# A change to a kernel

A Trainium2 kernel in raw Bass. Each change is traced through the code before it is run; then its result is given, and at the end why.

## The inputs

From the reference program:

~~~python
D_MODEL = 2048
BATCH = 1
SEQ = 256
DEPTH = 2
HEAD_DIM = 128
DN_HEADS = 6
DN_CONV = 4
DN_CHUNK = 64
POOL_WINDOWS = (2, 4, 8, 16)
POOL_GROUPS = 4
POOL_GROUP_DIM = 128
SWA_HEADS = 6
SWA_KV_HEADS = 2
SWA_WINDOW = 128
SWA_BLOCK = 128
ROPE_THETA = 10000.0
D_FF = 5632
FFN_CONV = 3
NORM_EPS = 1e-6
DN_W = DN_HEADS * HEAD_DIM
POOL_W = POOL_GROUPS * POOL_GROUP_DIM
SWA_W = SWA_HEADS * HEAD_DIM
SWA_KV_W = SWA_KV_HEADS * HEAD_DIM
MIX_W = DN_W + POOL_W + SWA_W
IN_SIZES = (3 * DN_W, DN_W, DN_HEADS, DN_HEADS, POOL_W, SWA_W, SWA_KV_W, SWA_KV_W)
IN_W = int(sum(IN_SIZES))
IN_OFFSETS = tuple(int(v) for v in np.cumsum(IN_SIZES)[:-1])
kernel_name = "hybrid_parallel_heads_deltanet_pool_swa"
_drawn_inputs = setup_inputs
def setup_inputs(seed: int = 0) -> dict:
    key = jax.random.key(seed)
    ks = jax.random.split(key, 24)
    f32 = jnp.float32
    def nrm(k, shape, scale):
        return jax.random.normal(k, shape, f32) * scale
    def gain(k, shape):
        return 1.0 + 0.02 * jax.random.normal(k, shape, f32)
    x = jax.random.normal(ks[0], (BATCH, SEQ, D_MODEL), f32)
    offs = jax.random.randint(ks[1], (BATCH, 1), 0, 1024)
    positions = (offs + jnp.arange(SEQ)[None, :]).astype(jnp.int32)
    dt = jnp.exp(jax.random.uniform(ks[2], (DEPTH, DN_HEADS), f32, math.log(1e-3), math.log(1e-1)))
    return {
        "x": x,
        "positions": positions,
        "norm_mix_pre": gain(ks[3], (DEPTH, D_MODEL)),
        "w_in": nrm(ks[4], (DEPTH, D_MODEL, IN_W), D_MODEL ** -0.5),
        "dn_conv_w": nrm(ks[5], (DEPTH, DN_CONV, 3 * DN_W), DN_CONV ** -0.5),
        "dn_a_log": jnp.log(jax.random.uniform(ks[6], (DEPTH, DN_HEADS), f32, 1.0, 16.0)),
        "dn_dt_bias": dt + jnp.log(-jnp.expm1(-dt)),
        "dn_norm_w": gain(ks[7], (DEPTH, HEAD_DIM)),
        "pool_w": nrm(ks[8], (DEPTH, POOL_GROUPS, POOL_GROUP_DIM, POOL_GROUP_DIM), POOL_GROUP_DIM ** -0.5),
        "pool_scale": gain(ks[9], (DEPTH, POOL_W)),
        "swa_sinks": nrm(ks[10], (DEPTH, SWA_HEADS), 1.0),
        "w_out": nrm(ks[11], (DEPTH, MIX_W, D_MODEL), MIX_W ** -0.5),
        "norm_mix_post": gain(ks[12], (DEPTH, D_MODEL)),
        "norm_ffn_pre": gain(ks[13], (DEPTH, D_MODEL)),
        "ffn_w_up": nrm(ks[14], (DEPTH, D_MODEL, 2 * D_FF), D_MODEL ** -0.5),
        "ffn_conv_w": nrm(ks[15], (DEPTH, FFN_CONV, 2 * D_FF), FFN_CONV ** -0.5),
        "ffn_conv_b": nrm(ks[16], (DEPTH, 2 * D_FF), 0.01),
        "ffn_w_down": nrm(ks[17], (DEPTH, D_FF, D_MODEL), D_FF ** -0.5),
        "norm_ffn_post": gain(ks[18], (DEPTH, D_MODEL)),
    }
def setup_inputs(seed=0):
    import zlib
    import numpy as np
    out = dict(_drawn_inputs(seed))
    spreads = {}
    factors = {'dn_norm_w': 3.948, 'pool_scale': 3.342, 'ffn_conv_b': 4.825, 'norm_ffn_post': 3.385}
    for name, (base, spread) in spreads.items():
        noise = np.random.default_rng([zlib.crc32(name.encode()), seed]).standard_normal(out[name].shape)
        drawn = base * np.exp(spread * noise) if base else spread * noise
        out[name] = jnp.asarray(drawn.astype(out[name].dtype))
    for name, factor in factors.items():
        out[name] = (out[name] * factor).astype(out[name].dtype)
    return out
~~~

## The kernel

This version passes the check below. Parts that the changes do not touch are left out, as marked.

~~~python
from contextlib import ExitStack
import concourse.bass as bass
import itertools
import numpy as np
from concourse import mybir
F32 = mybir.dt.float32
F32R = mybir.dt.float32r
I32 = mybir.dt.int32
ALU = mybir.AluOpType
ACT = mybir.ActivationFunctionType
AX = mybir.AxisListType
P = 128
D = 2048
T = 256
# ... lines 15 to 19 left out
DN_TILES = 3 * DN_H
# ... lines 21 to 25 left out
SWA_H, SWA_KV = 6, 2
REP = SWA_H // SWA_KV
# ... lines 28 to 38 left out
COL_SV = COL_SK + SWA_KV * HD
# ... lines 40 to 46 left out
HEAD = [(COL_SK, 40), (COL_SV, 42), (COL_SQ, 0), (COL_SQ + 256, 2), (COL_SQ + 512, 4)]
# ... lines 48 to 50 left out
OUT_ROWS = [10, 12, 14, 0, 2, 6, 8, 4]
# ... lines 52 to 55 left out
            + [(kind, x) for x in range(EARLY) for kind in (("k0", "k1") if x < SOON else ("k0", "k1", "c3"))]
            + [(kind, x) for x in range(EARLY, 8) for kind in ("k0", "k1", "c2", "c3")])
LAST = ((0, 0), (0, 1), (0, 2), (1, 0), (1, 1), (0, 3), (1, 2), (1, 3))
X_REST = {12: 5, 14: 6, 16: 7}
X_FREE = [2, 2, 2, 2, 3]
X_ACT = {6: 0, 7: 1, 8: 2, 9: 3, 10: 4}
X_DVE = {5: 0, 6: 1, 7: 2, 8: 3, 9: 4}
BANKS = (((2, 3, 0, 4), (6, 7, 1, 5)), ((1, 5, 0, 2), (6, 7, 3, 4)))
TURNED = tuple([(a, 0), (b, 0)] + [(bank, n) for bank in rest for n in range(2)]
               for a, b, rest in ((1, 0, (5, 6, 7, 3, 4, 6, 7)), (0, 4, (3, 6, 7, 1, 5, 6, 7))))
ALL_PLACES = {n: n for n in range(16)}
FILL_SWA = dict(scores=8, turned=4, out=4)
FILL_FULL = dict(turned=8, normed=2, products=2, n_turned=1, residual=(1, 1, 1, 1, 1), step=(1, 1, 1, 1, 2), uw=2,
                 states=(0.5, 0.5, 0.5, 0.5), steps=(0.5, 0.5, 0.5), out=2.5, end=0)
FILL_LAST = dict(turned=7, normed=2, products=2, n_turned=1, residual=(1, 1, 1, 1, 1), step=(1, 1, 1, 1, 1), uw=2,
# ... lines 71 to 82 stand in the diff
R_FC = R_ONE
R_FB = R_FC + FFN_TAPS * 2 * FT
R_ALL = R_FB + 2 * FT
FROWS = R_ALL - R_ONE
C_ID, C_U, C_LS, C_BD = 0, P, 2 * P, 3 * P
C_SWA = 4 * P
C_COR = C_SWA + 3 * P
C_INVF = C_COR + NPOOL * 16
C_SGN = C_INVF + 1
C_ALL = C_SGN + 1
def constants():
    c = np.zeros((P, C_ALL), np.float32)
    i, j = np.arange(P)[:, None], np.arange(P)[None, :]
    same = (i // CH) == (j // CH)
# ... lines 97 to 110 left out
def trunk(nc, a, out):
    with ExitStack() as ctx:
# ... lines 113 to 115 left out
        def sem(name):
            if name not in used:
                used[name] = ctx.enter_context(nc.semaphore(name))
            return used[name]
# ... lines 120 to 130 left out
        scr = sb("scratch", [P, 18, 512])
        const = sb("const", [P, C_ALL])
        cos_t = sb("cos_t", [P, T])
# ... lines 134 to 139 left out
        gate_g = sb("gate_g", [P, 7, 4])
# ... lines 141 to 148 left out
        ps = ctx.enter_context(nc.psum_tensor("ps", [P, 8, 512], F32))
# ... lines 150 to 153 left out
        inv_pair = inv_rms[:].unsqueeze(1).broadcast_to([P, 2, T])
        h_tok = scr[:, 0:8, :].rearrange("p a (b n) -> p (a b n)", b=1).rearrange("p (t d) -> p t d", t=TT)
        w_post = scr[:, 8:12, :]
        squares = scr[:, 12:16, :]
        y_ab = scr[:, 16:18, :].rearrange("p a (b n) -> p a b n", b=2)
        half = scr[:, 0:2, :].rearrange("p a (b n) -> p a b n", b=2)
        summed = scr[:, 2:4, :].rearrange("p a (b n) -> p a b n", b=2)
        (q_s, k_s, v_s, z_s, attn, _, _, kbeg, kdec, vb, pw, resid, u_m, e1, e2, vs, gb, eg_row) = (
            scr[:, i, :] for i in range(18))
        inv, o_m, low_m = v_s, e1, e1
        v_new, state = vs[:, 0:256], vs[:, 256:512]
        wq = scr[:, 5:7, :].rearrange("p a (m n) -> p (a m) n", m=2).rearrange("p m (c n) -> p m c n", c=4)
        w_of, qd_of = wq[:, :, 0:4:3, :], wq[:, :, 1:3, :]
        RESID_BANKS, STEP_BANKS = (3, 2), (6, 5)
        def chunk(ap, c):
            return mats(ap)[CH * c:CH * (c + 1), :, CH * c:CH * (c + 1)]
        def places(i, c):
            n = (5 - 2 * c) * CH
            flat_scr = scr[:, :, :].rearrange("p a n -> p (a n)")[:, i * 512 + CH * c:i * 512 + CH * c + 2 * n]
            return flat_scr.rearrange("p (h b n) -> p h b n", h=2, n=CH)[:, :, 0:3:2, :]
        def halves(ap):
# ... lines 175 to 181 stand in the diff
        rows2 = act_t[:, T_DN + 1:T_DN + 4, :].rearrange("p a n -> p (a n)").rearrange("p (l b n) -> p l b n", l=DEPTH, b=3)
        flat = act_t[:, T_QKV:T_Z, :].rearrange("p a n -> p (a n)")
        win = [flat[:, i * NPOOL * (T + 16):(i + 1) * NPOOL * (T + 16)].rearrange("p (g n) -> p g n", g=NPOOL)
               for i in range(2)]
        def mats(ap):
            return ap.rearrange("p (m n) -> p m n", m=4)
        def over(vec4):
            return vec4.unsqueeze(2).broadcast_to([P, 4, P])
        w_in = a["w_in"].rearrange("l (k p) n -> l p k n", p=P)
        w_up = a["ffn_w_up"].rearrange("l (k p) n -> l p k n", p=P)
        w_out = a["w_out"].rearrange("l (k p) n -> l p k n", p=P)
        w_down = a["ffn_w_down"].rearrange("l (k p) n -> l p k n", p=P)
        raw_a = raw[:, :, :].rearrange("p s (k n) -> p s k n", n=256)
        raw_b = raw[:, :, :].rearrange("p s (k n) -> p s k n", n=D)
# ... lines 196 to 251 left out
        def gates_act(act, l):
# ... lines 253 to 255 left out
            act.activation(gtmp[:, 1], gtmp[:, 1], ACT.Exp, scale=-1.0)
            act.activation(gtmp[:, 2], ba[:, :, 0:DN_H].rearrange("p t h -> p h t"), ACT.Exp, scale=-1.0)
# ... lines 258 to 266 left out
        def swa_act(act, l, kv, more, last, begin):
            v = l * SWA_KV + kv + 1
            act.wait_ge(sem("v_turned"), v)
            act.activation(v_tok, ps[:, 2, 0:T], ACT.Copy).then_inc(sem("v_tok_ready"), 1)
# ... lines 271 to 281 left out
            for i in range(REP):
                ins = act.activation(prob_t[:, i, :], ps[:, 5 + i, 0:3 * P], ACT.Copy)
# ... lines 284 to 289 left out
        def pool_act(act, l):
            act.wait_ge(sem("pool_mixed"), l + 1)
            for g in range(NPOOL):
                ins = act.activation(act_t[:, T_POOL + g, :], ps[:, 3 + 3 * (g // 2), (g % 2) * T:(g % 2 + 1) * T],
                                     ACT.Copy, scale=par_all[:, l, R_PS + g:R_PS + g + 1])
            ins.then_inc(sem("pool_out"), 1)
        def silu_qkv(act, l, g, ahead=0, parts=(0, 1, 2)):
            bufs = ((0, T_QKV), (1, T_QKV + DN_H), (2, T_QKV + 2 * DN_H))
            hold(act, sem("dn_tapped"), l * 9 + 3 * g + (3 * ahead + parts[-1] + 1))
            for dst, t0 in (bufs[i] for i in parts):
                two = act_t[:, bass.ds(2 * g + (2 * ahead + t0), 2), :].rearrange("p a (t c n) -> p a t c n", t=2, c=2)
                act.activation(places(dst, 0), two[:, :, :, 0, :], ACT.Silu)
                act.activation(places(dst, 1), two[:, :, :, 1, :], ACT.Silu).then_inc(sem("dn_silued"), 1)
        def delta_act(act, l, g, more, begin, ahead, last=False):
            v = l * NG + g + 1
            act.wait_ge(sem("kv_turned"), 2 * v - 1)
            act.wait_ge(sem("o_turned"), v)
            act.activation(e2, ps[:, 3, :], ACT.Square).then_inc(sem("k_squared"), 1)
            for c in range(2):
                act.activation(halves(e1)[:, :, 1 - c, :], halves(q_s)[:, :, c, :],
                               ACT.Square).then_inc(sem("q_squared"), 1)
            act.wait_ge(sem("delta_out"), v)
            hold(act, sem("evacuated"), l * A_PAIRS + 4 * g + (P_GROUP + 4 + 2))
            act.activation(z_s, act_t[:, bass.ds(2 * g + T_Z, 2), :].rearrange("p a n -> p (a n)"),
# ... lines 314 to 319 stand in the diff
            act.activation(e2, e2, ACT.Exp).then_inc(sem("decayed"), 1)
            act.activation(eg_row, ps[:, 2, :], ACT.Exp).then_inc(sem("eg_spread"), 1)
            more(3, 4)
            more(5)
            for k in range(5):
                act.wait_ge(sem("residual"), 5 * v - 4 + k)
                for c in range(2):
                    act.activation(chunk(resid, c), chunk(ps[:, RESID_BANKS[c], :], c),
                                   ACT.Copy).then_inc(sem("resid_copied"), 1)
                if k == 0:
                    begin(0)
# ... lines 331 to 336 stand in the diff
                act.preload_act_table_set("silu_and_others")
            act.wait_ge(sem("attn_ready"), v)
            ahead((0, 1))
            begin(2)
            more(12, 13)
            ahead((2,))
            act.wait_ge(sem("o_done"), v)
            for c in range(2):
                r = slice(CH * (1 - c), CH * (2 - c))
                act.activation(e2[r, :], ps[r, state_bank(c), :], ACT.Square).then_inc(sem("o_squared"), 1)
            for c in range(2):
                r = slice(CH * (1 - c), CH * (2 - c))
                act.activation(o_m[r, :], ps[r, state_bank(c), :], ACT.Copy).then_inc(sem("o_copied"), 1)
            more(14, 15)
        def gate_x_dve(dve, l):
            dve.drain()
            dve.tensor_tensor(gtmp[:, 0], ba[:, :, DN_H:NBA].rearrange("p t h -> p h t"),
                              heads_all[:, l, 1, :].unsqueeze(2).broadcast_to([P, DN_H, TT]), ALU.add)
            dve.drain().then_inc(sem("gate_x"), 1)
        def gates_dve(dve, l):
# ... lines 357 to 359 left out
            dve.tensor_scalar(gtmp[:, 2], gtmp[:, 2], 1.0, None, ALU.add)
            dve.drain()
            dve.tensor_tensor(gtmp[:, 0], gtmp[:, 0], gtmp[:, 1], ALU.add)
            dve.reciprocal(gate[:, 2], gtmp[:, 2])
            dve.drain()
            dve.scalar_tensor_tensor(gate[:, 0], gtmp[:, 0], -1.0,
                                     heads_all[:, l, 0, :].unsqueeze(2).broadcast_to([P, DN_H, TT]), ALU.mult, ALU.mult)
            dve.drain().then_inc(sem("gate_g_ready"), 1)
        def decays_dve(dve, l):
            dve.wait_ge(sem("gate_summed"), l + 1)
            dve.tensor_copy(gate[:, 1].rearrange("p h t -> p (h t)"), ps[:, 7, 0:12])
            dve.drain()
            dve.tensor_tensor(gtmp[:, 3].rearrange("p h t -> p (h t)"), ps[:, 7, 12:24],
                              gate[:, 1].rearrange("p h t -> p (h t)"), ALU.subtract)
            dve.drain().then_inc(sem("gate_sums"), 1)
        def rope_dve(dve, l, kv):
            q3 = act_t[:, T_SQ + 3 * kv:T_SQ + 3 * kv + 3, :]
            k1 = act_t[:, T_SK + kv:T_SK + kv + 1, :]
# ... lines 378 to 389 stand in the diff
            dve.scalar_tensor_tensor(prob, ps[:, 3:6, 0:3 * P], QSCALE,
                                     const[:, C_SWA:C_SWA + 3 * P].unsqueeze(1).broadcast_to([P, REP, 3 * P]),
                                     ALU.mult, ALU.add)
            dve.drain()
            dve.tensor_reduce(soft[:, 0, :, 0], prob[:, :, 0:P], AX.X, ALU.max)
            dve.tensor_reduce(soft[:, 0, :, 1], prob[:, :, P:3 * P], AX.X, ALU.max)
            dve.drain()
            sinks = heads_all[:, l, 2, 3 * kv:3 * kv + 3].unsqueeze(2).broadcast_to([P, REP, 2])
            dve.tensor_tensor(soft[:, 0], soft[:, 0], sinks, ALU.max)
            dve.drain()
            dve.tensor_scalar(soft[:, 1], soft[:, 0], -1.0, None, ALU.mult)
            dve.tensor_tensor(soft[:, 2], sinks, soft[:, 0], ALU.subtract)
            dve.drain().then_inc(sem("max_ready"), 1)
            more(0)
            taps(-1)
            dve.wait_ge(sem("exps_done"), v)
            dve.tensor_tensor(soft[:, 3], soft[:, 3], soft[:, 2], ALU.add)
            dve.drain()
            dve.reciprocal(soft[:, 3], soft[:, 3])
            dve.drain()
            for b, sl in ((0, slice(0, P)), (1, slice(P, 3 * P))):
                n = P * (b + 1)
                dve.tensor_tensor(prob[:, :, sl], prob[:, :, sl],
                                  soft[:, 3, :, b].unsqueeze(2).broadcast_to([P, REP, n]), ALU.mult)
# ... lines 414 to 421 stand in the diff
            dve.tensor_copy(act_t[:, T_SQ + 3 * kv:T_SQ + 3 * kv + 2, :].rearrange("p a n -> p (a n)"), ps[:, 3, :])
            dve.tensor_copy(act_t[:, T_SQ + 3 * kv + 2, :], ps[:, 4, 0:T])
            dve.drain().then_inc(sem("swa_out"), 1)
            more(6, 7)
        def delta_dve(dve, l, g, more, sums, taps, windowed=None):
            v = l * NG + g + 1
            last = windowed is not None
            dve.drain()
            dve.tensor_copy(gate_g[:], gate[:, :, bass.ds(2 * g, 2), :].rearrange("p v h t -> p v (h t)"))
            dve.drain()
            G, GC, BETA, EG, KD = (gate_g[:, i, :] for i in range(5))
            dve.tensor_copy(mats(gb), over(G)).then_inc(sem("g_spread"), 1)
            dve.wait_ge(sem("k_squared"), v)
            dve.tensor_reduce(vec[:, 1, :], mats(e2), AX.X, ALU.add)
            dve.tensor_tensor(vec[:, 6, :], BETA, EG, ALU.mult)
            dve.drain()
# ... lines 438 to 444 stand in the diff
            dve.drain()
            dve.tensor_tensor(vec[:, 6, :], vec[:, 6, :], vec[:, 2, :], ALU.mult)
            dve.scalar_tensor_tensor(vec[:, 10, :], BETA, -1.0, vec[:, 2, :], ALU.mult, ALU.mult)
            dve.drain()
            dve.tensor_tensor(mats(kbeg), mats(ps[:, 3, :]), over(vec[:, 6, :]), ALU.mult)
            dve.wait_ge(sem("kv_turned"), 2 * v)
            dve.tensor_tensor(mats(vb), mats(ps[:, 4, :]), over(vec[:, 7, :]), ALU.mult)
            dve.drain().then_inc(sem("scaled"), 1)
            more(1)
            dve.wait_ge(sem("gc_rows"), v)
            dve.tensor_tensor(mats(gb), mats(ps[:, 2, :]), over(GC), ALU.subtract)
            dve.drain()
            dve.tensor_scalar(e1, gb, 0.0, None, ALU.max)
            dve.tensor_scalar(e2, gb, 0.0, None, ALU.min)
            dve.drain().then_inc(sem("decay_arg"), 1)
            dve.tensor_scalar(vec[:, 4, :], ps[:, 5, 0:4], -2.0 * EPS * HD, EPS * EPS * HD, ALU.mult, ALU.add)
            more(2)
            dve.wait_ge(sem("decayed"), v)
            for m in range(4):
                em = mats(e1)[:, m, :]
                dve.scalar_tensor_tensor(em, em, vec[:, 10, m:m + 1], lower, ALU.mult, ALU.mult)
# ... lines 466 to 469 left out
            dve.tensor_tensor(mats(low_m), ident.unsqueeze(1).broadcast_to([P, 4, P]), mats(pw), ALU.subtract)
            dve.wait_ge(sem("n_turned"), v)
            dve.tensor_tensor(mats(inv), mats(ps[:, 5, :]), ident.unsqueeze(1).broadcast_to([P, 4, P]),
                              ALU.add).then_inc(sem("inv_ready"), 2)
# ... lines 474 to 476 left out
            dve.tensor_tensor(mats(e2), mats(e2), upper.unsqueeze(1).broadcast_to([P, 4, P]), ALU.mult)
# ... lines 478 to 481 left out
                if 1 <= k < DN_TAPS:
                    taps(0, (k,))
                dve.wait_ge(sem("inv_product"), 5 * v - 4 + k)
                for c in range(2):
                    dve.scalar_tensor_tensor(chunk(inv, c), chunk(inv, c), 2.0, chunk(ps[:, STEP_BANKS[c], :], c),
                                             ALU.mult, ALU.subtract).then_inc(sem("inv_ready"), 1)
                dve.drain()
                if k == 0:
                    dve.drain()
                    dve.wait_ge(sem("qk_done"), v)
                    dve.tensor_tensor(attn, ps[:, 7, :], e2, ALU.mult).then_inc(sem("attn_ready"), 1)
                if last and k == 1:
                    sums(1, 1)
            more(9)
# ... lines 496 to 503 stand in the diff
            dve.wait_ge(sem("u_copied"), v)
            for n in range(4):
                t, c = n // 2, n % 2
                for h in range(2):
                    m, b = 2 * h + t, c ^ h
                    r = slice(CH * b, CH * (b + 1))
                    dve.wait_ge(sem("ws_done"), 8 * v - 7 + 2 * n + h)
                    dve.tensor_tensor(v_new[r, h * P:(h + 1) * P], mats(u_m)[r, m, :],
                                      mats(ps[r, state_bank(b), :])[:, m, :],
                                      ALU.subtract).then_inc(sem("v_new_ready"), 1)
                if last and n == 0:
                    more(11)
                if not last and n < 3:
                    taps(2, (1 + n,))
                if not last and n == 3:
                    more(11)
                if n < 3:
                    for h in range(2):
                        dve.wait_ge(sem("state_add"), 6 * v - 5 + 2 * n + h)
                        sh = state[:, h * P:(h + 1) * P]
                        dve.scalar_tensor_tensor(sh, sh, gate_g[:, 5 + (c ^ h), 2 * h + t:2 * h + t + 1],
                                                 ps[:, 3 + 4 * h, 0:P], ALU.mult,
                                                 ALU.add).then_inc(sem("state_ready"), 1)
# ... lines 527 to 531 left out
            dve.tensor_reduce(vec[:, 8, :], mats(e2), AX.X, ALU.add)
            dve.drain()
            dve.scalar_tensor_tensor(vec[:, 8, :], vec[:, 8, :], 1.0 / HD, vec[:, 4, :], ALU.mult, ALU.add)
# ... lines 535 to 538 left out
            dve.tensor_tensor(mats(o_m), mats(o_m), over(vec[:, 9, :]), ALU.mult).then_inc(sem("o_ready"), 1)
# ... lines 540 to 547 left out
                                     ALU.mult, ALU.mult)
            dve.drain().then_inc(sem("delta_out"), 1)
        def gates_pe(pe, l):
            pe.wait_ge(sem("gate_g_ready"), l + 1)
            gm = gate[:, 0].rearrange("p h t -> p (h t)")
            chunk0, chunk1 = (block[:, CH * c:CH * c + 1].broadcast_to([P, P]) for c in range(2))
            for i, w in enumerate((upper, block, chunk0, chunk1)):
                ins = pe.matmul(ps[:, 7, 12 * i:12 * (i + 1)], w, gm, start=True, stop=True)
            ins.then_inc(sem("gate_summed"), 1)
        def swa_pe(pe, l, kv, more):
            v = l * SWA_KV + kv + 1
            pe.wait_ge(sem("swa_out"), v)
            pe.wait_ge(sem("evacuated"), l * A_PAIRS + 5)
            for t in range(TT):
                ins = pe.transpose(ps[:, 2, t * P:(t + 1) * P], act_t[:, T_SV + kv, t * P:(t + 1) * P], ident)
# ... lines 563 to 570 stand in the diff
                hold(pe, sem("gate_exp"), l + 1)
            pe.wait_ge(sem("p_ready"), v)
            for i in range(REP):
                for b in range(3):
                    ins = pe.transpose(ps[:, 5 + i, b * P:(b + 1) * P], prob[:, i, b * P:(b + 1) * P], ident)
            ins.then_inc(sem("p_turned"), 1)
            more(FILL_SWA["turned"])
            pe.wait_ge(sem("v_tok_ready"), v)
            pe.wait_ge(sem("prob_t_ready"), v)
            for i in range(REP):
                bank, c = 3 + i // 2, (i % 2) * T
                pt = prob_t[:, i, :]
                pe.matmul(ps[:, bank, c:c + P], v_tok[:, 0:P], pt[:, 0:P], start=i != 1, stop=True,
                          skip_group_check=True)
                pe.matmul(ps[:, bank, c + P:c + T], v_tok[:, 0:P], pt[:, P:2 * P], start=False, stop=False,
# ... lines 586 to 597 left out
        def delta_pe(pe, l, g, more, fill, tail=None, begin=False):
            def four(bank, w, r):
                w, r = mats(w), mats(r)
# ... lines 601 to 609 left out
            def turn(bank, src):
                for m in range(4):
                    ins = pe.transpose(ps[:, bank, m * P:(m + 1) * P], mats(src)[:, m, :], ident)
                return ins
            v = l * NG + g + 1
            def turn_kv(v):
                for i, src in enumerate((k_s, v_s)):
                    pe.wait_ge(sem("dn_silued"), 4 * v - 2 + i)
                    turn(3 + i, src).then_inc(sem("kv_turned"), 1)
# ... lines 619 to 621 left out
            more(fill["turned"])
            pe.wait_ge(sem("q_squared"), 2 * v)
            for m in range(4):
                pe.matmul(ps[:, 5, m:m + 1], mats(e1)[:, m, :], mhalf[:, 0:1], start=True, stop=True)
            pe.wait_ge(sem("g_spread"), v)
            for m in range(4):
                ins = pe.matmul(ps[:, 2, m * P:(m + 1) * P], mats(gb)[:, m, :], upper, start=True, stop=True)
            ins.then_inc(sem("gc_rows"), 1)
            four(6, k_s, k_s).then_inc(sem("kk_done"), 1)
            pe.wait_ge(sem("delta_out"), v)
            four(7, k_s, q_s).then_inc(sem("qk_done"), 1)
            more(fill["normed"])
            more(fill["products"])
            pe.wait_ge(sem("n_ready"), v)
# ... lines 636 to 641 stand in the diff
                more(fill["residual"][k])
                hold(pe, sem("resid_copied"), 10 * v - 8 + 2 * k)
                chunks(STEP_BANKS, resid, inv).then_inc(sem("inv_product"), 1)
                more(fill["step"][k])
            pe.wait_ge(sem("inv_ready"), 12 * v)
            pe.wait_ge(sem("attn_ready"), v)
            four(7, kbeg, inv).then_inc(sem("w_done"), 1)
            for m in range(4):
                for c in range(2):
                    r = slice(CH * c, CH * (c + 1))
                    ins = pe.matmul(ps[r, 5, m * P:(m + 1) * P], chunk(inv, c)[:, m, :], vb[r, m * P:(m + 1) * P],
# ... lines 653 to 658 stand in the diff
                    return slice(CH * (c ^ h), CH * ((c ^ h) + 1))
                for h in range(2):
                    m, b = 2 * h + t, c ^ h
                    pe.wait_ge(sem("state_ready"), 8 * v - 7 + 2 * n + h)
                    pe.matmul(ps[:, state_bank(b), m * P:(m + 1) * P],
                              wq[:, m, 2 * b:2 * b + 2, :].rearrange("p c n -> p (c n)"),
                              state[:, h * P:(h + 1) * P], start=True, stop=False,
                              skip_group_check=True).then_inc(sem("ws_done"), 1)
                more(fill["states"][n])
                hold(pe, sem("v_new_ready"), 8 * v - 7 + 2 * n + 1)
                if n < 3:
                    for h in range(2):
                        m = 2 * h + t
                        pe.matmul(ps[:, 3 + 4 * h, 0:P], kdec[rows_of(h), m * P:(m + 1) * P],
# ... lines 673 to 693 left out
        def param_loads(l):
# ... lines 695 to 703 left out
            rest = [(rows2[p0:p0 + r1 - r0, l, b, :], src[l, r0:r1, :])
                    for src, r0, r1, b, p0 in ((fc, 0, 128, 0, 0), (fc, 128, 256, 1, 0),
                                               (fc, 256, 264, 2, 0), (fb, 0, 88, 2, 8))]
            rest += [(heads_all[:, l, i, :], a[name][at(l), :].broadcast_to([P, DN_H]))
# ... lines 708 to 710 left out
        def _(sp):
# ... lines 712 to 715 left out
            def first_pair(s):
                dst, src = raw_a[:, 1, 4 * s:4 * s + 4, :], w_in[0, :, 4 * s:4 * s + 4, HEAD[0][0]:HEAD[0][0] + 256]
                if s < 3:
                    sp.dma_start(dst, src).then_inc(sem(f"first_in{s}"), 16)
                else:
                    sp.dma_start(dst, src).then_inc(landed[1], 16)
# ... lines 722 to 724 left out
            def pair(l, q, j, dst, src):
                sp.wait_ge(lo_done, l * SUBS + 8 * j + (4 * q if q < 3 else 4 * q + 4))
                sp.dma_start(dst, src).then_inc(landed[slot(l, q)], 16)
# ... lines 728 to 733 left out
            def post_weights(l, name):
                sp.dma_start(w_post.rearrange("p a n -> p (a n)"),
                             a[name][at(l), :].broadcast_to([P, D])).then_inc(sem("post_w_in"), 16)
            for l in range(DEPTH):
                sp.wait_ge(sem("mixed"), l + 1)
                if l == 0:
# ... lines 740 to 743 left out
                    sp.dma_start(scr[:, 0, 0:T].bitcast(I32),
                                 a["positions"].broadcast_to([P, T])).then_inc(sem("pos_in"), 16)
# ... lines 746 to 760 left out
                for u in range(4 * N_OUT):
# ... lines 762 to 764 left out
                    row, to = OUT_ROWS[xp], raw[:, slot(l, q), p * 1024:(p + 1) * 1024]
                    if kind[0] == "k":
                        row += int(kind[1])
                        sp.dma_start(to, w_out[l, :, row, 0:1024]).then_inc(landed[slot(l, q)], 16)
                    else:
                        c = int(kind[1]) * 512
                        sp.dma_start(to.rearrange("p (k n) -> p k n", k=2),
# ... lines 772 to 789 left out
        def _(pool):
            pool.memset(mhalf[:], -0.5).then_inc(sem("mhalf_set"), 1)
            pool.wait_ge(sem("mhalf_set"), 1)
            def root(dst, src, n, of, value, done):
                pool.wait_ge(sem(of), value)
                pool.tensor_tensor(dst, src, mhalf[:, 0:n], ALU.pow).then_inc(sem(done), 1)
# ... lines 796 to 799 left out
            def windows(l):
# ... lines 801 to 805 left out
                pool.tensor_tensor(win[1][:, :, 17:], tiles[:, :, 1:], tiles[:, :, 0:T - 1], ALU.add)
                pool.tensor_copy(win[1][:, :, 16:17], tiles[:, :, 0:1])
                for i in range(1, NPOOL):
                    src, dst = win[i % 2], win[(i + 1) % 2]
                    pool.drain()
                    pool.tensor_tensor(dst[:, i:, 16:], src[:, i:, 16:], src[:, i:, 16 - 2 ** i:16 + T - 2 ** i],
                                       ALU.add)
# ... lines 813 to 829 left out
        def _(act):
# ... lines 831 to 833 left out
            def hi_part(l, q, j, s):
# ... lines 835 to 838 left out
                act.activation(weight_part(w_hi, q, s), raw_part(l, q, s), ACT.Copy).then_inc(hi_done, 1)
            def tile_half(l, q, j, i):
# ... lines 841 to 843 left out
                act.activation(tile_halves(q, i), ps[:, i, T:2 * T], ACT.Copy).then_inc(sem("tile_half"), 1)
# ... lines 845 to 850 left out
            def gate_hi(l):
                act.wait_ge(sem("gates_in"), 16 * l)
                act.activation(gw_hi[:], gw[:], ACT.Copy).then_inc(hi_done, 4)
            def pre_norm(l, f, col, blocks=range(8), sums=True):
                later = {1: (0, 0), 2: (0, 1), 3: (0, 2), 4: (0, 3), 5: (1, 0), 6: (1, 1)}
                for b in blocks:
                    for k in (2 * b, 2 * b + 1):
                        if k < 2 or k % 2 == 0:
                            act.wait_ge(sem("h_turned"), turned_count(l, f, k))
                        act.activation(h_hi[:, k, :], turned(f, k), ACT.Copy,
                                       scale=par_all[:, l, col + k:col + k + 1]).then_inc(sem("h_hi_done"), 1)
# ... lines 862 to 888 left out
            def x_hi(l, q, j, k, subs=None):
                act.wait_ge(sub_used, l * SUBS + 8 * j + (4 * q if subs is None else subs + 4))
                act.activation(h_hi[:, 2 * (q % 2):2 * (q % 2) + 2, :], act_t[:, bass.ds(k, 2), :],
                               ACT.Copy).then_inc(sem("x_hi_done"), 1)
            def out_x_hi(l, xp):
                act.activation(h_hi[:, 2 * xp:2 * xp + 2, :], act_t[:, OUT_TILES[xp]:OUT_TILES[xp] + 2, :],
                               ACT.Copy).then_inc(sem("x_hi_done"), 1)
# ... lines 896 to 904 left out
            for l in range(DEPTH):
                if l == 0:
                    for s in range(4):
# ... lines 908 to 911 left out
                        act.activation(w_hi[:, own(1, s), :], raw[:, 1, s * 1024:(s + 1) * 1024],
                                       ACT.Copy).then_inc(hi_done, 1)
# ... lines 914 to 917 left out
                    act.activation(gw_hi[:], gw[:], ACT.Copy).then_inc(sem("first_gw_hi"), 1)
# ... lines 919 to 923 left out
                for q in range(2, P_GROUP + 1):
# ... lines 925 to 928 left out
                    if q == 2:
                        act.wait_ge(sub_used, sub_count(l, 0))
                        act.activation(gate_half[0:NBA, :], ps[0:NBA, GATE_BANK, T:2 * T],
                                       ACT.Copy).then_inc(sem("gate_half"), 1)
                    if l == 0 and q == 3:
                        act.wait_ge(sem("angle_ready"), 1)
                        act.activation(sin_t[:], scr[:, 1, 0:T], ACT.Sin).then_inc(sem("sined"), 1)
                        act.activation(cos_t[:], scr[:, 1, 0:T], ACT.Sin, scale=0.5).then_inc(sem("sined"), 1)
# ... lines 937 to 941 left out
                    def more(*places):
                        for n in places:
                            hi_part(l, q + (n + 4) // 4, j, n % 4)
                            if n in halves_at:
                                pair, i = halves_at[n]
                                tile_half(l, q + pair, j, i)
                    return more
                def conv_begin(q, tile, count):
                    act.wait_ge(sem("conv_scaled"), l * 9 + count)
                    for i in range(2):
                        ins = act.activation(act_t[:, bass.ds(tile + (T_QKV + i), 1), :].rearrange("p a n -> p (a n)"),
                                             scaled[:, q % 2, i, :], ACT.Copy,
                                             scale=par_all[:, l, bass.ds(tile + (R_DNC + 3 * DN_TILES + i), 1)])
                    ins.then_inc(sem("conv_begun"), 1)
                for kv in range(SWA_KV):
                    q = P_GROUP + 2 * kv
                    def begin(i):
                        if 0 <= 2 * kv + i < 3:
                            conv_begin(q + i, DN_H * (2 * kv + i), 2 * kv + i + 1)
                    def first_silu():
                        if kv + 1 == SWA_KV:
                            act.preload_act_table_set("silu_and_others")
                            act.wait_ge(sem("swa_out"), l * SWA_KV + SWA_KV + 1)
                            silu_qkv(act, l, 0)
                    swa_act(act, l, kv, more_of(q, 0, HALVES_SWA), first_silu, begin)
# ... lines 967 to 970 left out
                def more_last(*places):
                    for place in places:
                        if place in FEW_PLACES:
                            n = FEW_PLACES[place]
                            hi_part(l, P_POOL + (n + 4) // 4, 0, n % 4)
                        if place in HALVES_LAST:
                            pair, i = HALVES_LAST[place]
# ... lines 978 to 995 left out
                def ffn_half(l, j, ab):
                    act.wait_ge(sub_used, sub_count(l, P_UP + ab, j))
                    act.activation(half[:, ab], up_pair(ab, T), ACT.Copy).then_inc(sem("half_out"), 1)
# ... lines 999 to 1026 left out
        def _(dve):
# ... lines 1028 to 1034 left out
            def mean(kind, l, f, t, ssq, ms):
                dve.tensor_reduce(small[:, ssq + 16 + t:ssq + 17 + t], small[:, ssq + 4 * t:ssq + 4 * t + 4], AX.X,
                                  ALU.add)
                dve.drain()
                dve.tensor_scalar(small[:, ms + t:ms + t + 1], small[:, ssq + 16 + t:ssq + 17 + t], 1.0 / D, EPS,
                                  ALU.mult, ALU.add).then_inc(sem(kind + "_ms"), 1)
# ... lines 1041 to 1063 left out
            def update_first(l, f):
                dve.wait_ge(sem("post_rs"), 4 * l + (2 * f + 2))
                for i, name in enumerate(("x_first", "x_new1")):
                    xc = x[:, 1, 256 * i:256 * (i + 1)]
                    dve.scalar_tensor_tensor(xc, h_tok[:, 1, 256 * i:256 * (i + 1)], small[:, 45:46], xc,
                                             ALU.mult, ALU.add).then_inc(sem(name), 1)
            def update(l, f, t, c):
# ... lines 1071 to 1073 left out
                dve.scalar_tensor_tensor(xc, h_tok[:, t, c * 512:(c + 1) * 512], small[:, 44 + t:45 + t], xc,
                                         ALU.mult, ALU.add).then_inc(sem(f"x_new{t}"), 1)
# ... lines 1076 to 1092 left out
            def norm_out(l, f, lo_next):
# ... lines 1094 to 1103 left out
                dve.tensor_reduce(small[:, 21:22], small[:, 4:7], AX.X, ALU.add)
                dve.drain()
                dve.tensor_scalar(small[:, 21:22], small[:, 21:22], 1.0 / D, EPS, ALU.mult, ALU.add)
# ... lines 1107 to 1109 left out
                dve.scalar_tensor_tensor(small[:, 41:42], small[:, 7:8], 1.0 / D, small[:, 21:22], ALU.mult,
                                         ALU.add).then_inc(sem("post_ms"), 1)
# ... lines 1112 to 1153 left out
            def angles():
                dve.wait_ge(sem("const_in"), 16)
                dve.wait_ge(sem("pos_in"), 16)
                pos, ang, turns = scr[:, 2, 0:T], scr[:, 1, 0:T], scr[:, 3, 0:T]
                dve.tensor_copy(pos, scr[:, 0, 0:T].bitcast(I32))
# ... lines 1159 to 1161 left out
                dve.tensor_scalar(turns, ang, 1.0 / (2 * np.pi), MAGIC, ALU.mult, ALU.add)
# ... lines 1163 to 1165 left out
                for part in TWO_PI:
                    dve.scalar_tensor_tensor(ang, turns, -part, ang, ALU.mult, ALU.add)
                    dve.drain()
                dve.tensor_scalar(ang, ang, PI_IN, -PI_IN, ALU.min, ALU.max).then_inc(sem("angle_ready"), 1)
            def turns_of():
                dve.wait_ge(sem("sined"), 2)
                dve.tensor_scalar(sin_t[:], sin_t[:], const[:, C_SGN:C_SGN + 1], None, ALU.mult)
                dve.tensor_tensor(cos_t[:], cos_t[:], cos_t[:], ALU.mult)
                dve.drain()
                dve.tensor_scalar(cos_t[:], cos_t[:], -2.0, 1.0, ALU.mult, ALU.add)
# ... lines 1176 to 1184 left out
            for l in range(DEPTH):
# ... lines 1186 to 1194 left out
                def tile_sum(q, j, i, dst):
                    dve.wait_ge(sem("tile_half"), tile_count(l, q, j, i))
                    dve.tensor_tensor(dst, ps[:, i, 0:T], tile_halves(q, i), ALU.add).then_inc(sem("tile_out"), 1)
# ... lines 1198 to 1207 left out
                for i, (_, tile) in enumerate(HEAD):
# ... lines 1209 to 1212 left out
                    if i == 0:
# ... lines 1214 to 1216 left out
                        dve.tensor_tensor(gate_rows[0:NBA, :], ps[0:NBA, GATE_BANK, 0:T], gate_half[0:NBA, :], ALU.add)
# ... lines 1218 to 1227 left out
                    if l == 0 and i == 2:
                        turns_of()
                        late_params()
                    if i == 1:
                        if l == 0:
                            dve.wait_ge(sem("params_in"), LATE_PARAMS)
                        dve.wait_ge(sem("gates_turned"), l + 1)
                        for h in range(2):
                            dve.tensor_copy(ba[:, :, h::2],
                                            ps[:, 7, 64 + h * TT * NBA:64 + (h + 1) * TT * NBA].rearrange(
                                                "p (t n) -> p t n", t=TT)[:, :, h::2])
                        gate_x_dve(dve, l)
                    if i == 2:
                        gates_dve(dve, l)
# ... lines 1242 to 1247 stand in the diff
                            lo_part(l, q + (n + 4) // 4, j, n % 4)
                            if n in sums_at:
                                sums(*sums_at[n])
                    return more
                def conv_taps(q, j, tile, begun, some=(1, 2, 3)):
                    if 1 in some:
                        dve.wait_ge(sem("conv_begun"), l * 9 + begun)
                    for k in some:
                        if k > 1:
                            dve.drain()
                        for i in range(2):
                            y = act_t[:, bass.ds(tile + (T_QKV + i), 1), k:T].rearrange("p a n -> p (a n)")
                            tap = par_all[:, l, bass.ds(tile + (R_DNC + (3 - k) * DN_TILES + i), 1)]
                            ins = dve.scalar_tensor_tensor(y, scaled[:, q % 2, i, 0:T - k], tap, y,
                                                           ALU.mult, ALU.add)
                    if DN_TAPS - 1 in some:
                        ins.then_inc(sem("dn_tapped"), 1)
                for kv in range(SWA_KV):
                    q = P_GROUP + 2 * kv
                    def sums(pair, i):
                        if 2 * kv + pair < 3:
# ... lines 1269 to 1271 left out
                    def taps(i):
                        if 0 <= 2 * kv + i < 3:
                            conv_taps(q + i, 0, DN_H * (2 * kv + i), 2 * kv + i + 1)
                    swa_dve(dve, l, kv, more_of(q, 0, SUMS_SWA, sums), sums, taps)
# ... lines 1276 to 1295 left out
                def more_last(*places):
                    for place in places:
                        if place in FEW_LATER:
                            n = FEW_LATER[place]
# ... lines 1300 to 1316 left out
                def taps(l, j, ab):
                    dve.wait_ge(sem("half_out"), l * N_UP + 2 * j + (ab + 1))
                    dve.tensor_tensor(summed[:, ab], up_pair(ab, 0), half[:, ab],
                                      ALU.add).then_inc(sem("evacuated"), 1)
# ... lines 1321 to 1323 left out
                    for i in range(2):
                        dve.tensor_scalar(y_ab[:, ab, i, :], summed[:, ab, i, :],
                                          par_all[:, l, bass.ds(2 * j + (R_FC + 2 * 2 * FT + ab * FT + i), 1)],
                                          par_all[:, l, bass.ds(2 * j + (R_FB + ab * FT + i), 1)], ALU.mult, ALU.add)
                    for k in range(1, FFN_TAPS):
                        dve.drain()
                        for i in range(2):
                            y = y_ab[:, ab, i, k:T]
                            ins = dve.scalar_tensor_tensor(
                                y, summed[:, ab, i, 0:T - k],
                                par_all[:, l, bass.ds(2 * j + (R_FC + (2 - k) * 2 * FT + ab * FT + i), 1)], y,
                                ALU.mult, ALU.add)
# ... lines 1336 to 1362 left out
        def _(pe):
# ... lines 1364 to 1435 left out
            def keep_clock(dst, count):
                any_col = mhalf[:, 0:1].broadcast_to([P, P])
# ... lines 1438 to 1477 left out
            def spread_rms(l, f):
                pe.wait_ge(sem("pre_rs"), 4 * l + (2 * f + 2))
                for t in range(TT):
                    ins = pe.matmul(ps[:, RMS_BANK, t * P:(t + 1) * P], small[:, 52 + t:53 + t].broadcast_to([P, P]),
# ... lines 1482 to 1598 left out
            for l in range(DEPTH):
# ... lines 1600 to 1612 left out
                    def more(count):
                        for n in itertools.islice(left, int(2 * count)):
                            quarter_a(l, q + n // 16, j, n // 4 % 4, n % 4)
                    return more
                for kv in range(SWA_KV):
                    swa_pe(pe, l, kv, more_of(P_GROUP + 2 * kv, 0, 16))
# ... lines 1619 to 1623 left out
                    def more(count):
                        for n in itertools.islice(left, int(2 * count)):
                            if n < 32:
                                quarter_a(l, P_POOL + n // 16, 0, n // 4 % 4, n % 4)
                            else:
                                out_quarter(l, (n - 32) // 4, n // 2 % 2, n % 2)
# ... lines 1630 to 1663 left out
~~~

## The check

Each version is built for the chip and then run in the instruction-level simulator with its race detector on. The run must end, and the outputs must be finite and agree with the reference within bounds. A version can fail by a data race, a semaphore race, a deadlock, NaN or inf, wrong values, a read of memory that it has not written, or a refusal by the build. The simulator fills memory that was never written with NaN and refuses most reads of bytes that still belong to an earlier tile.

## Change 1, to the kernel above

~~~diff
--- before.py
+++ after.py
@@ -71,12 +71,12 @@
                  states=(0.5, 0.5, 0.5, 0.5), steps=(0.5, 0.5, 0.5), out=2.5, end=2)
 HALVES_SWA = {1: (0, 0), 3: (0, 1), 5: (1, 0), 7: (1, 1)}
 HALVES_FULL = {1: (0, 0), 2: (0, 1), 5: (1, 0), 7: (1, 1), 9: (2, 0), 11: (2, 1), 13: (3, 0), 15: (3, 1)}
-HALVES_LAST = {1: (0, 0), 4: (0, 1), 6: (1, 0), 7: (1, 1)}
+HALVES_LAST = {1: (0, 0), 3: (0, 1), 6: (1, 0), 7: (1, 1)}
 SUMS_SWA = {3: (0, 1), 5: (1, 0), 7: (1, 1)}
 SUMS_FULL = {1: (0, 0), 2: (0, 1), 5: (1, 0), 6: (1, 1), 8: (2, 0), 11: (3, 0), 15: (3, 1)}
 SUMS_LAST = {1: (0, 0), 5: (1, 0)}
-FEW_LATER = {0: 0, 1: 1, 3: 2, 4: 3, 5: 4, 7: 5, 8: 6, 9: 7, 10: 8, 11: 9, 12: 10, 14: 11, 15: 12}
-FEW_PLACES = {0: 0, 1: 1, 3: 2, 4: 3, 6: 4, 8: 5, 9: 6, 10: 7, 11: 8, 12: 9, 13: 10, 14: 11, 15: 12}
+FEW_LATER = {0: 0, 1: 1, 2: 2, 4: 3, 5: 4, 7: 5, 8: 6, 9: 7, 10: 8, 11: 9, 12: 10, 14: 11, 15: 12}
+FEW_PLACES = {0: 0, 1: 1, 2: 2, 4: 3, 6: 4, 8: 5, 9: 6, 10: 7, 11: 8, 12: 9, 13: 10, 14: 11, 15: 12}
 R_PRE, R_FFN, R_DNC, R_PS = 0, KT, 2 * KT, 2 * KT + DN_TAPS * DN_TILES
 R_DNW = R_PS + NPOOL
 R_ONE = R_DNW + 1
@@ -175,7 +175,8 @@
             return ap.rearrange("p (m c n) -> p m c n", m=4, c=2)
         def state_bank(c):
             return 2 if c else 6
-        rope_x, roped = scr[:, 0:2, :].rearrange("p a (b n) -> p (a b) n", n=T), scr[:, 2:4, :].rearrange("p a (b n) -> p (a b) n", n=T)
+        rope_x, roped = ([scr[:, i:i + 2, :].rearrange("p a (b n) -> p (a b) n", n=T) for i in two]
+                         for two in ((0, 14), (2, 12)))
         v_tok = scr[:, 5, 0:T]
         prob, prob_t = scr[:, 6:9, 0:3 * P], scr[:, 9:12, 0:3 * P]
         rows1 = act_t[:, T_DN, :].rearrange("p (l n) -> p l n", l=DEPTH)
@@ -314,6 +315,11 @@
                            ACT.Silu).then_inc(sem("dn_silued"), 1)
             act.preload_act_table_set("exp_and_others")
             more(0, 1)
+            act.wait_ge(sem("g_spread"), v)
+            for m in range(4):
+                ins = act.activation(mats(kdec)[:, m, :], mats(ps[:, 3, :])[:, m, :], ACT.Copy,
+                                     scale=gate_g[:, 4, m:m + 1])
+            ins.then_inc(sem("kdec_made"), 1)
             more(2)
             act.wait_ge(sem("decay_arg"), v)
             act.activation(e1, e1, ACT.Exp, scale=-1.0)
@@ -331,6 +337,9 @@
                 more(6 + k)
             begin(1)
             more(11)
+            act.wait_ge(sem("w_done"), v)
+            act.activation(w_of, ps[:, 7, :].rearrange("p (m c n) -> p m c n", m=4, c=2),
+                           ACT.Copy).then_inc(sem("w_copied"), 1)
             act.wait_ge(sem("uw_done"), v)
             act.activation(u_m, ps[:, 5, :], ACT.Copy).then_inc(sem("u_copied"), 1)
             if not last:
@@ -378,12 +387,12 @@
             dve.drain()
             for src, c0, n in ((q3, 0, 3), (k1, 3, 1)):
                 for to, of in ((0, 64), (64, 0)):
-                    dve.tensor_tensor(rope_x[to:to + 64, c0:c0 + n, :], src[of:of + 64],
+                    dve.tensor_tensor(rope_x[kv][to:to + 64, c0:c0 + n, :], src[of:of + 64],
                                       sin_t[of:of + 64, :].unsqueeze(1).broadcast_to([64, n, T]), ALU.mult)
-                dve.tensor_tensor(roped[:, c0:c0 + n, :], src, cos_t[:].unsqueeze(1).broadcast_to([P, n, T]),
+                dve.tensor_tensor(roped[kv][:, c0:c0 + n, :], src, cos_t[:].unsqueeze(1).broadcast_to([P, n, T]),
                                   ALU.mult)
             dve.drain()
-            dve.tensor_tensor(roped, roped, rope_x, ALU.add).then_inc(sem("roped"), 1)
+            dve.tensor_tensor(roped[kv], roped[kv], rope_x[kv], ALU.add).then_inc(sem("roped"), 1)
         def swa_dve(dve, l, kv, more, sums, taps):
             v = l * SWA_KV + kv + 1
             dve.wait_ge(sem("scores_done"), v)
@@ -414,8 +423,6 @@
             dve.drain().then_inc(sem("p_ready"), 1)
             sums(0, 0)
             more(1, 2, 3)
-            if kv + 1 < SWA_KV:
-                rope_dve(dve, l, kv + 1)
             more(4, 5)
             taps(0)
             dve.wait_ge(sem("pv_done"), v)
@@ -438,7 +445,6 @@
             dve.tensor_scalar(vec[:, 1, :], vec[:, 1, :], EPS, None, ALU.add)
             dve.drain().then_inc(sem("k_ms"), 1)
             more(0)
-            dve.tensor_tensor(mats(kdec), mats(ps[:, 3, :]), over(KD), ALU.mult)
             dve.wait_ge(sem("k_rs"), v)
             dve.tensor_tensor(vec[:, 2, :], vec[:, 3, :], vec[:, 3, :], ALU.mult)
             dve.tensor_tensor(vec[:, 7, :], BETA, vec[:, 3, :], ALU.mult)
@@ -496,8 +502,6 @@
             taps(1)
             dve.memset(state, 0.0)
             more(10)
-            dve.wait_ge(sem("w_done"), v)
-            dve.tensor_copy(w_of, ps[:, 7, :].rearrange("p (m c n) -> p m c n", m=4, c=2))
             dve.drain().then_inc(sem("state_ready"), 2)
             if not last:
                 sums(2, 1)
@@ -563,8 +567,8 @@
             ins.then_inc(sem("v_turned"), 1)
             pe.wait_ge(sem("roped"), v)
             for i in range(REP):
-                pe.matmul(ps[:, 3 + i, 0:P], roped[:, i, 0:P], roped[:, 3, 0:P], start=True, stop=True)
-                ins = pe.matmul(ps[:, 3 + i, P:3 * P], roped[:, i, P:T], roped[:, 3, :], start=True, stop=True)
+                pe.matmul(ps[:, 3 + i, 0:P], roped[kv][:, i, 0:P], roped[kv][:, 3, 0:P], start=True, stop=True)
+                ins = pe.matmul(ps[:, 3 + i, P:3 * P], roped[kv][:, i, P:T], roped[kv][:, 3, :], start=True, stop=True)
             ins.then_inc(sem("scores_done"), 1)
             more(FILL_SWA["scores"])
             if kv == 0:
@@ -636,6 +640,7 @@
             pe.wait_ge(sem("eg_spread"), v)
             turn(5, pw).then_inc(sem("n_turned"), 1)
             more(fill["n_turned"])
+            pe.wait_ge(sem("kdec_made"), v)
             for k in range(5):
                 hold(pe, sem("inv_ready"), 12 * v - 10 + 2 * k)
                 chunks(RESID_BANKS, inv, low_m).then_inc(sem("residual"), 1)
@@ -653,6 +658,7 @@
                                     start=m == 0, stop=True, skip_group_check=True)
             ins.then_inc(sem("uw_done"), 1)
             more(fill["uw"])
+            pe.wait_ge(sem("w_copied"), v)
             for n in range(4):
                 t, c = n // 2, n % 2
                 def rows_of(h):
@@ -1242,6 +1248,8 @@
                     if i == 3:
                         rope_dve(dve, l, 0)
                         decays_dve(dve, l)
+                    if i == 4:
+                        rope_dve(dve, l, 1)
                 def more_of(q, j, sums_at, sums):
                     def more(*places):
                         for n in places:
~~~

### Trace

1. Hunks in order.
 - Tables: `HALVES_LAST` moves half (0,1) from place 4 to 3. `FEW_LATER` and `FEW_PLACES` move n=2 from place 3 to 2.
 - `rope_x`/`roped` become lists: kv 0 in scr 0:2 and 2:4, kv 1 in scr 14:16 and 12:14.
 - ACT makes `kdec` (scr 8) from bank 3 with `gate_g[:, 4, m:m+1]`; new `kdec_made`.
 - ACT copies bank 7 to `w_of` (scr 5:7); new `w_copied`.
 - `rope_dve` and the score matmuls index `[kv]`.
 - The rope call in `swa_dve` goes; `i == 4` of the head loop gets one.
 - DVE loses its kdec product and its w copy with `w_done`.
 - PE gains waits on `kdec_made` and `w_copied`.

2. Tables. Does `more_last` still issue n in order? ACT: place 0 gives n=0, 1 gives n=1 then half (0,0), 2 gives n=2, 3 gives half (0,1), 4 gives n=3, 6 gives n=4. The n stay ascending and the halves stay ordered, so the counted semaphores keep their meaning. ACT place 2 now precedes `decay_arg`, and DVE place 2 precedes `decayed`. Could PE need something later before it frees that part? Before `n_ready`, PE issues 7+2+2 units, 22 quarters. Quarters 16 to 21 touch pair 1, sub 0 and 1, made at places 0 and 1. Half (0,1) needs pair 0, which ends by quarter 15, inside `normed`, before `n_ready`. The internal waits of `hi_part` are left out, but the full groups do n=2 at place 2 with the same skeleton.

3. Rope inputs. `HEAD` gives k, v, q tiles 0-1, 2-3, 4-5. kv 1 needs q tiles 3, 4, 5, complete at i=4, and k tile 1, complete at i=0. The call stands after `i == 3`'s block and `rope_dve` opens with a drain. For l=0, `turns_of()` ran at i=2, so cos and sin exist. kv 0's output goes to `T_SQ+0..2`, not the tiles read by kv 1.

4. Rope buffers. Shapes: `scr[:, 12:14, :]` is 1024 elements, giving [P,4,256], enough for 3 q and 1 k. Does SWA kv 0 overwrite scr 12:16 before kv 1's scores? `v_tok` is scr 5, `prob` 6:9, `prob_t` 9:12; they end below 12. `squares` is scr 12:16, a norm buffer; the HEAD evacuations use `inv_rms`, derived from those sums, so the norm appears to be behind them, though its lines are left out. The later users are `u_m`, `e1`, `e2`, `vs` of the delta group. ACT's first `e1` write follows `silu_qkv`, which waits `swa_out` at 2l+3, after kv 1's PE work. DVE's own `vs` writes follow its `swa_dve` for kv 1, which waited `scores_done`. No overlap.

5. Semaphore `roped`: DVE raises it to 2l+1 at i=3 and 2l+2 at i=4; PE waits v = 2l+kv+1. A value already higher than v is harmless, because both increments are from DVE in order and kv 0's buffer is not rewritten by kv 1.

6. `kdec` on ACT. Who writes `gate_g`? DVE copies it, drains, then `dve.tensor_copy(mats(gb), over(G)).then_inc(sem("g_spread"), 1)`. `act.wait_ge(sem("g_spread"), v)` therefore covers it. Row 4 is KD by the unpacking, and m = 2h+t matches. Bank 3 is guarded by the earlier `kv_turned` wait of 2v-1. A per-partition scale with Copy is legal; `conv_begin` has that form, and the Trainium skill's ScalarE page describes scale as a per-partition pointer operand.

7. Reuse. PE overwrites bank 3 through `RESID_BANKS` = (3, 2) at k=0; `pe.wait_ge(sem("kdec_made"), v)` stands just before. It also covers the later `kdec[rows_of(h), ...]` reads. The previous group's reads of kdec are behind ACT's `delta_out` wait. The next `gate_g` write on DVE follows the group's end, which consumes ACT's `o_squared`/`o_copied`, later in ACT order than the kdec instructions. No cycle: g_spread needs nothing later from ACT.

8. Do two engines now use bank 3 together? DVE reads it in `mats(kbeg), mats(ps[:, 3, :])` after `k_rs`; ACT reads it after `g_spread`. Nothing orders these. Both are reads, so no bytes change and the values hold. By the PSUM page of the Trainium skill, ScalarE and VectorE reads of one bank and quadrant at one time do raise a collision on the chip. The check here is a simulator race detector; whether it counts read against read is not shown. A related base pattern: from k=2 on, `pre_norm` reads tiles k and k+1 of one bank (`TURNED` lists n=0,1 per bank there) with an increment after each; the DVE consumer is left out. This stays an open risk rather than a certainty.

9. `w_of` on ACT. `w_done` comes after PE's `inv_ready` 12v and `attn_ready`. ACT waits for it after `begin(1)` and `more(11)`, so DVE's `taps(1)` is supplied. DVE reaches 12v inside its k loop with ACT's five `resid_copied` pairs already issued. PE then does four(7), uw, `more(fill["uw"])`, and only then waits `w_copied`; ACT needs only `w_done` for that. No ring.

10. Readers of wq. PE reads `wq[:, m, 2*b:2*b+2, :]` after both `w_copied` and `state_ready`. `qd_of` occupies c=1,2, still under DVE's drain and `state_ready`; `w_of` is c=0,3, disjoint. The source and output are both [P,4,2,64]. Bank 7 is next written by `ps[:, 3 + 4 * h, 0:P]` with h=1, after the new wait. DVE's `attn` read of bank 7 precedes `attn_ready`.

11. Waits that left DVE with `w_done`: does a later DVE write rely on it? v_new is written after `u_copied`, and ACT raises that after `w_done` and `uw_done`. The state memset already stood before the removed wait. Nothing printed is uncovered.

12. Weighing. Deadlock, stale reads and wrong values find no support in the printed lines. The riskiest new access is ACT's read of bank 3: against PE it is closed by `pe.wait_ge(sem("kdec_made"), v)`, while against DVE's kbeg read it is unordered, read against read. If the detector counts that as a bank conflict, the failure would be B. The forecast is a pass.

Verdict before the run: it passes the check (chance of passing: 73 in 100).

### Result

The version failed with a data race.

~~~text
PsumBankConflict: PSUM bank conflict (core 0): DVE READ(ps) and the earlier Activation READ(ps) both use PSUM bank 3, partitions 0-31, and nothing orders them: the earlier instruction is Activation instruction #143 and engine DVE is only synchronized with Activation instructions through #137.
Prior Instruction I-846 : ACT Activation out=[dt.float32@scratch_set+4480:[[9216, 128], [1, 128]]] in=[dt.float32@ps_set+1920:[[4096, 128], [1, 128]], 0, dt.float32@gate_g_set+19:[[28, 128], [1, 1]], 0] func=ActivationFunctionType.Copy  update:S[kdec_made]++1
Current Instruction I-2902 : DVE TensorTensor out=[dt.float32@scratch_set+3584:[[9216, 128], [1, 512]]] in=[dt.float32@ps_set+1536:[[4096, 128], [1, 512]], dt.float32@vec_set+24:[[44, 128], [1, 4], [0, 128]]] op=AluOpType.mult 
~~~

## Trying a fix

Step 8 found this: bank 3 is read by Activation (I-846, the `kdec` copy raising `kdec_made`) and DVE (I-2902, the `kbeg` product) unordered. DVE is synchronized only through Activation #137, the copy is #143. Waiting for `scaled` on ACT orders both and covers `gate_g`.

~~~diff
--- before.py
+++ after.py
@@ -316,5 +316,5 @@
             act.preload_act_table_set("exp_and_others")
             more(0, 1)
-            act.wait_ge(sem("g_spread"), v)
+            act.wait_ge(sem("scaled"), v)
             for m in range(4):
                 ins = act.activation(mats(kdec)[:, m, :], mats(ps[:, 3, :])[:, m, :], ACT.Copy,
~~~

DVE raises `scaled` after a drain behind the `kbeg` product, so the ACT reads of bank 3 follow it, and `g_spread` lies earlier on DVE. A ring is unlikely: DVE reaches `scaled` without ACT's place 2, and ACT already waits for the later `decay_arg`. The bank 7 reads are ordered through `attn_ready` and `w_done`. The remaining risks are a left-out increment of `scaled` and a second fault that the first one hid. Chance of passing: 82 in 100.

The patched version passed the check.

The passing run confirms that `scaled` orders the two reads of bank 3 and that the run ends; the patched version was not run on a chip. The patch cures the fault. It orders slightly more than needed, since the Copies now also follow the `kv_turned` wait and the `vb` product on bank 4, and gives up that possible overlap. `kdec` stays on ACT. That no ring forms rested partly on left-out lines.

## Why change 1 failed

The deciding rule is in the message and on the PSUM page of the Trainium skill: accesses of two engines to one bank and 32-partition quadrant must be ordered, reads included. Before the change DVE made both products itself, and `k_squared` ordered ACT's earlier Square of the bank. A chip would be harmed if the reads overlap: the page measures ScalarE-read against VectorE-read raising `PSUM_COLLISION`, with mostly wrong data.

The trace in hindsight. Step 8 found the exact pair and wrote "Nothing orders these", then played it down to an open risk: "Both are reads, so no bytes change and the values hold." The PSUM page contradicts that for a chip: colliding readers mostly get wrong data, and the rule counts reads against reads. The step left open whether the detector counts such a pair, though it had itself cited the collision.

Its appeal to `pre_norm` as "a related base pattern" proved nothing, since the step itself said that the pattern's DVE consumer is left out. The printed waits pointed to the fault: `g_spread` runs from DVE to ACT, `k_rs` is likely raised by Pool from DVE's own `k_ms` (that call is left out), and in the printed lines only PE waited for `kdec_made`.

Step 12 repeated "unordered, read against read" and still forecast a pass. Step 9's absence of a ring is borne out by the patched version, which keeps those lines and ran to its end.

To carry over. When one of several reads of a PSUM bank moves from VectorE to ScalarE, look for a wait that orders it against each of the reads that stay, because two reads of one bank and quadrant by different engines also conflict.
